# A change to a kernel

A Trainium2 kernel in Tile for eight cores. Each change is traced through the code before it is run; then its result is given, and at the end why.

## The inputs

From the reference program:

~~~python
D_MODEL = 1024
BATCH = 1
SEQ = 512
DEPTH = 2
D_MIX = D_MODEL
CHUNK = 128
A_GROUPS = 4
A_WIDTH = D_MIX // 4
A_HEAD = A_WIDTH // A_GROUPS
B_GROUPS = 4
B_WIDTH = D_MIX // 4
CONV_W = 3
C_HEADS = 4
C_WIDTH = D_MIX // 2
C_HEAD = C_WIDTH // C_HEADS
ROPE_BASE = 10000.0
D_PROJ = 2 * A_WIDTH + 3 * B_WIDTH + 4 * C_WIDTH
D_FF = 2816
MACARON = 0.5
EPS = 1e-6
kernel_name = "hybrid_gmlp_shortconv_retention_macaron"
_drawn_inputs = setup_float32
def setup_float32(seed: int = 0) -> dict:
    key = jax.random.key(0)
    ks = jax.random.split(key, 18)
    f32 = jnp.float32
    def w(k, shape, fan_in):
        return jax.random.normal(k, shape, f32) * (fan_in ** -0.5)
    def gain(k, shape):
        return 1.0 + 0.1 * jax.random.normal(k, shape, f32)
    return {
        "x": jax.random.normal(ks[0], (BATCH, SEQ, D_MODEL), f32),
        "ffn1_norm": gain(ks[1], (DEPTH, D_MODEL)),
        "ffn1_w_gate": w(ks[2], (DEPTH, D_MODEL, D_FF), D_MODEL),
        "ffn1_w_up": w(ks[3], (DEPTH, D_MODEL, D_FF), D_MODEL),
        "ffn1_w_down": w(ks[4], (DEPTH, D_FF, D_MODEL), D_FF),
        "mix_norm": gain(ks[5], (DEPTH, D_MODEL)),
        "w_in": w(ks[6], (DEPTH, D_MODEL, D_PROJ), D_MODEL),
        "gmlp_v_norm": gain(ks[7], (DEPTH, A_WIDTH)),
        "gmlp_w_s": w(ks[8], (DEPTH, A_GROUPS, CHUNK, CHUNK), CHUNK),
        "gmlp_b_s": 1.0 + 0.1 * jax.random.normal(ks[9], (DEPTH, A_GROUPS, CHUNK), f32),
        "conv_w": w(ks[10], (DEPTH, CONV_W, B_WIDTH), CONV_W),
        "ret_gn": gain(ks[11], (DEPTH, C_WIDTH)),
        "w_out": w(ks[12], (DEPTH, D_MIX, D_MODEL), D_MIX),
        "ffn2_norm": gain(ks[13], (DEPTH, D_MODEL)),
        "ffn2_w_gate": w(ks[14], (DEPTH, D_MODEL, D_FF), D_MODEL),
        "ffn2_w_up": w(ks[15], (DEPTH, D_MODEL, D_FF), D_MODEL),
        "ffn2_w_down": w(ks[16], (DEPTH, D_FF, D_MODEL), D_FF),
        "final_norm": gain(ks[17], (D_MODEL,)),
    }
def setup_float32(seed=0):
    import zlib
    import numpy as np
    out = dict(_drawn_inputs(seed))
    spreads = {}
    factors = {}
    for name, (base, spread) in spreads.items():
        noise = np.random.default_rng([zlib.crc32(name.encode()), seed]).standard_normal(out[name].shape)
        drawn = base * np.exp(spread * noise) if base else spread * noise
        out[name] = __import__('jax').numpy.asarray(drawn.astype(out[name].dtype))
    for name, factor in factors.items():
        out[name] = (out[name] * factor).astype(out[name].dtype)
    return out
def setup_inputs():
    return {k: jnp.asarray(v).astype(jnp.bfloat16) for k, v in setup_float32(0).items()}
~~~

## The kernel

This version passes the check below. Lines that stand in the diff are not repeated here, as marked.

~~~python
import math
import ml_dtypes
import numpy as np
import concourse.bass as bass
from concourse import mybir
BF = mybir.dt.bfloat16
F32 = mybir.dt.float32
ALU = mybir.AluOpType
ACT = mybir.ActivationFunctionType
SYNC = mybir.DependencyInfo(mybir.DependencyClass.Sync, mybir.DependencyReason.DATA)
NCORE = 8
S, D, FF = 512, 1024, 2816
FL = FF // NCORE
DEPTH = 2
NCH = 4
KT = D // 128
EPS = 1e-6
MT = [(0, 128), (128, 128), (256, 96)]
PW = 640
ALL8 = ("core_a", "core_b", "hbm")
def input_shard_spec():
    spec = {}
    for f in ("ffn1", "ffn2"):
        spec[f + "_w_gate"] = (None, None, ALL8)
        spec[f + "_w_up"] = (None, None, ALL8)
        spec[f + "_w_down"] = (None, ALL8, None)
    spec["w_in"] = (None, ALL8, None)
    return spec
def _const_bf16():
    ident = np.eye(128, dtype=np.float64)
    a = np.arange(16)
    sel = (np.arange(128)[:, None] % 16 == a[None, :]).astype(np.float64)
    shifts = []
    for i in range(2):
        m = np.zeros((128, 128))
        for t in range(128):
            s = t - 2 + i
            if s >= 0:
                m[s, t] = 1.0
        shifts.append(m)
    halos = []
    for i in range(2):
        m = np.zeros((128, 128))
        for t in range(128):
            s = t - 2 + i
            if s < 0:
                m[128 + s, t] = 1.0
        halos.append(m)
    half = 64
    inv = np.power(np.float32(10000.0), -np.arange(half, dtype=np.float32) / np.float32(half))
    ang = (np.arange(S, dtype=np.float32)[:, None] * inv[None, :]).astype(np.float64)
    cos = np.cos(ang).reshape(NCH, 128, half).transpose(1, 0, 2).reshape(128, NCH * half)
    sin = np.sin(ang).reshape(NCH, 128, half).transpose(1, 0, 2).reshape(128, NCH * half)
    cols = [ident, sel, 0.5 * sel, *shifts, *halos, np.ones((128, 1)), np.zeros((128, 1)), cos, sin]
    return np.ascontiguousarray(np.concatenate(cols, axis=1).astype(ml_dtypes.bfloat16))
def _const_f32():
    ident16 = np.zeros((128, 16))
    ident16[:16] = np.eye(16)
    ones = np.ones((128, 128))
    neghalf = np.full((128, 1), -0.5)
    return np.ascontiguousarray(np.concatenate([ident16, ones, neghalf], axis=1).astype(np.float32))
def _const_core():
    out = np.zeros((NCORE, 128, 132), dtype=np.float64)
    t = np.arange(128)
    for c in range(NCORE):
        h = c // 2
        lg = math.log1p(-(2.0 ** (-5.0 - h)))
        scale = 128.0 ** -0.5
        mask = (t[None, :] >= t[:, None]).astype(np.float64)
        out[c, :, 0:128] = mask * (scale * np.exp(-lg * (t + 1.0)))[:, None]
        out[c, :, 128] = scale * np.exp(lg * (127.0 - t))
        out[c, :, 129] = EPS / np.exp(2.0 * lg * (t + 1.0))
        out[c, :, 130] = np.exp(lg * 128.0)
        out[c, :, 131] = 4.0 * EPS
    return np.ascontiguousarray(out.astype(np.float32))
def kernel(tc, ins, outs):
    nc = tc.nc
    G = [list(range(NCORE))]
    pid = nc.sync.partition_id()
    hd = nc.sync.snap(pid // 2)
    odd = nc.sync.snap(pid % 2)
    pid_v = nc.vector.partition_id()
    cb_np, cf_np, cc_np = _const_bf16(), _const_f32(), _const_core()
    cb_d = nc.inline_tensor(cb_np, name="const_bf")
    cf_d = nc.inline_tensor(cf_np, name="const_f32")
    cc_d = nc.inline_tensor(cc_np, name="const_core")
    import contextlib
    with contextlib.ExitStack() as es:
# ... lines 89 to 98 stand in the diff
        o = 0
        ident = cb[:, 0:128]
        sel1 = cb[:, 128:144]
        selh = cb[:, 144:160]
        shift = [cb[:, 160:288], cb[:, 288:416], ident]
        halo = [cb[:, 416:544], cb[:, 544:672]]
        ones_b = cb[:, 672:673]
        cosv = cb[:, 674:674 + 256].rearrange("p (n f) -> p n f", n=NCH)
        sinv = cb[:, 930:930 + 256].rearrange("p (n f) -> p n f", n=NCH)
        ident16 = cf[0:16, 0:16]
        ones16 = cf[0:16, 16:144]
        neghalf = cf[:, 144:145]
        decay = cc[:, 0:128]
        zeta = cc[:, 128:129]
        epsc = cc[:, 129:130]
        gamc = cc[:, 130:131]
        eps4 = cc[:, 131:132]
        xs = [cst.tile([128, D], BF, name=f"xs{n}") for n in range(NCH)]
        nc.sync.dma_start(out=xs[0][:], in_=ins["x"][0, 0:128, :])
        nc.sync.dma_start(out=cb[:], in_=cb_d[:])
        nc.sync.dma_start(out=cf[:], in_=cf_d[:])
        gB = cst.tile([128, D], BF, name="gB")
        nc.sync.dma_start(out=gB[:], in_=ins["ffn1_norm"][0:1, :].to_broadcast([128, D]))
        warm = cst.tile([128, 1], F32, name="warm")
        nc.scalar.activation(warm[0:16, :], cf[0:16, 144:145], ACT.Silu)
        W = {}
        def ffn_tiles(l, f):
            W[l, f] = (
                wts.tile([128, KT, FL], BF, name=f"wg{l}{f}"),
                wts.tile([128, KT, FL], BF, name=f"wu{l}{f}"),
                wts.tile([128, 3, D], BF, name=f"wd{l}{f}"),
            )
        def ffn_loads(l, f):
            wg, wu, wd = W[l, f]
            out = []
            for nm, t in (("gate", wg), ("up", wu)):
                src = ins[f"{f}_w_{nm}"][l].rearrange("(k p) f -> p k f", p=128)
                for k in range(0, KT, 4):
                    out.append((t[:, k:k + 4, :], src[:, k:k + 4, :]))
            for j, (m0, mw) in enumerate(MT):
                out.append((wd[0:mw, j, :], ins[f"{f}_w_down"][l, m0:m0 + mw, :]))
            return out
        for l in range(DEPTH):
            for f in ("ffn1", "ffn2"):
                ffn_tiles(l, f)
        def emit_load(pair, after=None):
            d = nc.sync.dma_start(out=pair[0], in_=pair[1])
            if after is not None:
# ... lines 147 to 162 stand in the diff
            ins["mix_norm"][1], ins["ffn2_norm"][1], None,
        ]
        g8 = cst.tile([8, 6, 128], BF, name="g8")
        for i, s_ in enumerate(gsrc):
            src = ins["final_norm"][:] if s_ is None else s_
            nc.sync.dma_start(out=g8[:, i, :], in_=src.rearrange("(k p) -> k p", p=128))
        nc.sync.dma_start(out=cc[:], in_=cc_d[bass.ds(pid, 1)].rearrange("o p f -> (o p) f"))
        wraw = [None] * DEPTH
        wst = [None] * DEPTH
        win = [wts.tile([128, KT, PW], BF, name=f"win{l}") for l in range(DEPTH)]
        wout = [wts.tile([128, D], BF, name=f"wout{l}") for l in range(DEPTH)]
        wsn = [cst.tile([128, 128], BF, name=f"wsn{l}") for l in range(DEPTH)]
        wsT = [cst.tile([128, 128], BF, name=f"wsT{l}") for l in range(DEPTH)]
        bsc = [cst.tile([128, 1], BF, name=f"bsc{l}") for l in range(DEPTH)]
        bsh = [cst.tile([128, 1], F32, name=f"bsh{l}") for l in range(DEPTH)]
        vgB = [cst.tile([128, 32], BF, name=f"vgB{l}") for l in range(DEPTH)]
        cwB = [cst.tile([128, 3, 32], BF, name=f"cwB{l}") for l in range(DEPTH)]
        gnB = [cst.tile([128, 64], BF, name=f"gnB{l}") for l in range(DEPTH)]
        def mix_small_loads(l, after=None):
            def ld(o_, i_):
                emit_load((o_, i_), after)
            ld(wout[l][0:32, :], ins["w_out"][l, bass.ds(pid * 32, 32), :])
            ld(wout[l][32:64, :], ins["w_out"][l, bass.ds(pid * 32 + 256, 32), :])
            ld(wout[l][64:128, :], ins["w_out"][l, bass.ds(pid * 64 + 512, 64), :])
            ld(wsn[l][:], ins["gmlp_w_s"][l, bass.ds(hd, 1)].rearrange("o t s -> (o t) s"))
            ld(bsc[l][:], ins["gmlp_b_s"][l, bass.ds(hd, 1)].rearrange("o (t u) -> (o t) u", u=1))
            ld(vgB[l][:], ins["gmlp_v_norm"][l:l + 1, bass.ds(pid * 32, 32)].to_broadcast([128, 32]))
            ld(gnB[l][:], ins["ret_gn"][l:l + 1, bass.ds(pid * 64, 64)].to_broadcast([128, 64]))
# ... lines 191 to 197 stand in the diff
            nc.gpsimd.affine_select(
                out=wsT[l][:], in_=tmp[:], pattern=[[1, 128]], compare_op=ALU.is_ge,
                fill=0.0, base=0, channel_multiplier=-1,
            )
            nc.vector.tensor_scalar(bsh[l][:], bsc[l][:], 0.5, None, ALU.mult)
        def mix_win_load(l, after=None):
            wraw[l] = wts.tile([128, 3328], BF, name="wraw")
# ... lines 205 to 215 stand in the diff
                for s_ in range(2):
                    cp(dst[:, :, s_, :], src)
            vsrc = r[:, 2304:2816].rearrange("p (h s f) -> p h s f", s=2, f=64)
            for s_ in range(2):
                dst = t[:, :, 256 + 64 * s_:320 + 64 * s_].rearrange("p (h s) f -> p h s f", s=2)
                cp(dst[:, :, 0, :], vsrc[:, :, s_, :])
                cp(dst[:, :, 1, :], vsrc[:, :, 1 - s_, :])
            cp(t[:, :, 384:448], r[:, 2816:3328].rearrange("p (c f) -> p c f", c=8))
            cp(t[:, :, 448:480], r[:, 0:256].rearrange("p (c f) -> p c f", c=8))
            asrc = r[:, 256:512].rearrange("p (h s f) -> p h s f", s=2, f=32)
            for s_ in range(2):
                dst = t[:, :, 480 + 32 * s_:512 + 32 * s_].rearrange("p (h s) f -> p h s f", s=2)
                cp(dst[:, :, 0, :], asrc[:, :, s_, :])
                cp(dst[:, :, 1, :], asrc[:, :, 1 - s_, :])
# ... lines 230 to 238 stand in the diff
            tc.collective(
                replica_groups=G,
                shared_outs=[t[:] for t in recv + xTg + fin + win],
                sems=NS,
            )
        )
        sem_i = [0]
        def exchange(out_ap, in_ap, **kw):
            s_ = coll.sems[sem_i[0]]
# ... lines 248 to 329 stand in the diff
            nc.vector.tensor_tensor(t2[:], qk[:], sn.unsqueeze(1).to_broadcast([128, 4, 64]), ALU.mult)
            rot = act.tile([128, 2, 2, 64], BF, name="rot")
            t1v = t1[:].rearrange("p (q h) f -> p q h f", h=2)
# ... lines 333 to 387 stand in the diff
            nc.vector.scalar_tensor_tensor(z2[:], th[:], 1.0, ab[:, 0:96], ALU.add, ALU.mult)
            st2 = act.tile([128, 6], F32, name="st2")
            mv2 = act.tile([128, 2], F32, name="mv2")
            nc.vector.bn_stats(st2[:], z2[:, 32:96])
            nc.vector.bn_aggr(mv2[:], st2[:])
            ve2 = act.tile([128, 1], F32, name="ve2")
            nc.vector.tensor_scalar(ve2[:], mv2[:, 1:2], 4.0 * EPS, None, ALU.add)
            ra = act.tile([128, 1], F32, name="ra")
# ... lines 396 to 423 stand in the diff
                if j == 0:
# ... lines 425 to 439 stand in the diff
            nc.scalar.activation(sq[:], xr[:], ACT.Square)
# ... lines 441 to 446 stand in the diff
            ms = act.tile([16, 1], F32, name="ms2")
# ... lines 448 to 512 stand in the diff
~~~

## The check

Each version is built for the chip and then run in the instruction-level simulator with its race detector on. The run must end, and the outputs must be finite and agree with the reference within bounds. A version can fail by a data race, a semaphore race, a deadlock, NaN or inf, wrong values, a read of memory that it has not written, or a refusal by the build. The simulator fills memory that was never written with NaN and refuses most reads of bytes that still belong to an earlier tile. Tile gives a tile its slot at its first write; tiles of one tag take their slots in the order in which the code first writes them, while other ready work may be reordered; a deadlock over slots is found when the kernel is built.

## Change 1, to the kernel above

~~~diff
--- before.py
+++ after.py
@@ -89,10 +89,16 @@
         cst = es.enter_context(tc.sbuf_pool(name="cst", bufs=1))
         wts = es.enter_context(tc.sbuf_pool(name="wts", bufs=1))
         xch = es.enter_context(tc.sbuf_pool(name="xch", bufs=1))
-        act = es.enter_context(tc.sbuf_pool(name="act", bufs=2))
-        pmm = es.enter_context(tc.psum_pool(name="pmm", bufs=4))
+        xrp = es.enter_context(tc.sbuf_pool(name="xrp", bufs=2))
+        big = es.enter_context(tc.sbuf_pool(name="big", bufs=2))
+        act = es.enter_context(tc.sbuf_pool(name="act", bufs=3))
+        pmm = es.enter_context(tc.psum_pool(name="pmm", bufs=3))
         pdn = es.enter_context(tc.psum_pool(name="pdn", bufs=2))
-        psm = es.enter_context(tc.psum_pool(name="psm", bufs=2))
+        pss = es.enter_context(tc.psum_pool(name="pss", bufs=1))
+        pmx = es.enter_context(tc.psum_pool(name="pmx", bufs=1))
+        ptp = es.enter_context(tc.psum_pool(name="ptp", bufs=1))
+        EN = mybir.EngineType
+        es.enter_context(tc.manual_schedule(engines={EN.PE, EN.Activation, EN.DVE, EN.Pool}))
         cb = cst.tile([128, cb_np.shape[1]], BF, name="cb")
         cf = cst.tile([128, cf_np.shape[1]], F32, name="cf")
         cc = cst.tile([128, 132], F32, name="cc")
@@ -147,16 +153,14 @@
                 tc.add_manual_dep(d.ins, after.ins.name, SYNC, reason="pace")
             return d
         first = ffn_loads(0, "ffn1")
-        for p_ in first[:2]:
+        def load_x(n):
+            nc.sync.dma_start(out=xs[n][:], in_=ins["x"][0, n * 128:(n + 1) * 128, :])
+        for p_ in first[:4]:
             emit_load(p_)
-        for n in range(1, 2):
-            nc.sync.dma_start(out=xs[n][:], in_=ins["x"][0, n * 128:(n + 1) * 128, :])
-        for p_ in first[2:4]:
-            emit_load(p_)
-        for n in range(2, NCH):
-            nc.sync.dma_start(out=xs[n][:], in_=ins["x"][0, n * 128:(n + 1) * 128, :])
+        load_x(1)
         for p_ in first[4:]:
             emit_load(p_)
+        load_x(2)
         gT = cst.tile([128, 6, KT], BF, name="gT")
         gsrc = [
             ins["mix_norm"][0], ins["ffn2_norm"][0], ins["ffn1_norm"][1],
@@ -191,7 +195,7 @@
             for i in range(3):
                 ld(cwB[l][:, i, :], ins["conv_w"][l, i:i + 1, bass.ds(pid * 32, 32)].to_broadcast([128, 32]))
         def mix_small_prep(l):
-            pt = psm.tile([128, 128], BF, name="pt", tag="sm")
+            pt = ptp.tile([128, 128], BF, name="pt", tag="tp")
             nc.tensor.transpose(pt[:], wsn[l][:], ident)
             tmp = act.tile([128, 128], BF, name="wstmp")
             nc.scalar.mul(tmp[:], pt[:], 0.5)
@@ -205,11 +209,12 @@
             wst[l] = wts.tile([128, NCORE, PW], BF, name="wst")
             for j in range(2):
                 emit_load((wraw[l][:, j * 1664:(j + 1) * 1664], ins["w_in"][l, :, j * 1664:(j + 1) * 1664]), after)
-        def mix_win_stage(l):
+        def mix_win_stage_parts(l):
             r, t = wraw[l], wst[l]
             eng = nc.gpsimd
+            parts = []
             def cp(o_, i_):
-                eng.tensor_copy(o_, i_)
+                parts.append(lambda: eng.tensor_copy(o_, i_))
             for j, base in ((0, 1280), (128, 1792)):
                 src = r[:, base:base + 512].rearrange("p (h f) -> p h f", h=4)
                 dst = t[:, :, j:j + 128].rearrange("p (h s) f -> p h s f", s=2)
@@ -230,9 +235,10 @@
             for j in range(3):
                 cp(t[:, :, 544 + 32 * j:576 + 32 * j],
                    r[:, 512 + 256 * j:768 + 256 * j].rearrange("p (c f) -> p c f", c=8))
+            return parts
         recv = [xch.tile([128, D], BF, name=f"recv{n}") for n in range(NCH)]
         xTg = [xch.tile([128, NCORE, KT, 16], BF, name=f"xTg{n}") for n in range(NCH)]
-        fin = [xch.tile([128, D], BF, name=f"fin{n}") for n in range(NCH)]
+        fin = xs
         NBLK = 3 * DEPTH
         NS = 2 * NCH * NBLK + DEPTH
         coll = es.enter_context(
@@ -248,82 +254,154 @@
             sem_i[0] += 1
             inc = coll.remote_dma_broadcast_einops(out_ap, in_ap, remote_sem=s_, **kw)
             coll.wait_inc(s_, inc, acquire=[out_ap])
+        now = [0.0]
+        tasks = []
+        locks = set()
+        last_mm = [None]
+        def spawn(gen, ready, lock=None, prio=0):
+            tasks.append([ready, len(tasks), gen, lock])
+        def run_segment(t):
+            tasks.remove(t)
+            _, order, gen, lock = t
+            if lock is not None:
+                locks.add(lock)
+            try:
+                dur, delay, nlock = next(gen)
+            except StopIteration:
+                return
+            now[0] += dur
+            tasks.append([now[0] + delay, order, gen, nlock])
+        def drain_ready(until=None):
+            while True:
+                lim = now[0] if until is None else until
+                c = [t for t in tasks if t[0] <= lim and not (t[3] is not None and t[3] in locks)]
+                if not c:
+                    if until is not None:
+                        now[0] = max(now[0], until)
+                    return
+                t = min(c, key=lambda q: (q[0], q[1]))
+                now[0] = max(now[0], t[0])
+                run_segment(t)
+        def main(dur):
+            now[0] += dur
+            drain_ready()
         xT0 = [xch.tile([128, KT, 128], BF, name=f"xT0{n}") for n in range(NCH)]
         xres = [None] * NCH
         selown = cst.tile([128, 16], BF, name="selown")
         nc.vector.tensor_copy(selown[:], cb[:, bass.ds(pid_v * 16, 16)])
+        xready = {}
         def init_chunk(n):
-            junk = act.tile([128, D], BF, name="junk")
+            junk = big.tile([128, D], BF, name="junk", tag="ini0")
             ss = act.tile([128, 1], F32, name="ss")
             nc.scalar.activation(junk[:], xs[n][:], ACT.Square, accum_out=ss[:])
+            xg = big.tile([128, D], BF, name="xg0")
+            nc.vector.tensor_tensor(xg[:], xs[n][:], gB[:], ALU.mult)
             ms = act.tile([128, 1], F32, name="ms")
             nc.vector.tensor_scalar(ms[:], ss[:], 1.0 / D, EPS, ALU.mult, ALU.add)
             rs = act.tile([128, 1], F32, name="rs")
             nc.gpsimd.tensor_tensor(rs[:], ms[:], neghalf, ALU.pow)
-            xn = act.tile([128, D], BF, name="xn0")
-            nc.vector.scalar_tensor_tensor(xn[:], xs[n][:], rs[:], gB[:], ALU.mult, ALU.mult)
+            yield 0.0, 2.2, None
+            xn = big.tile([128, D], BF, name="xn0")
+            nc.vector.tensor_scalar(xn[:], xg[:], rs[:], None, ALU.mult)
+            yield 0.0, 0.5, None
             pt = pmm.tile([128, KT, 128], BF, name="pt0", tag="mm")
             for k in range(KT):
                 nc.tensor.transpose(pt[:, k, :], xn[:, k * 128:(k + 1) * 128], ident)
             nc.scalar.copy(xT0[n][:, 0:4, :], pt[:, 0:4, :])
             nc.vector.tensor_copy(xT0[n][:, 4:8, :], pt[:, 4:8, :])
+            yield 0.5, 0.6, None
+            xready[0, n] = now[0]
         def init_res(n):
-            pr = psm.tile([128, 128], F32, name="pr", tag="sm")
+            pr = pss.tile([128, 160], F32, name="ps", tag="ss")
             for k in range(KT):
                 nc.tensor.matmul(pr[:, k * 16:(k + 1) * 16], xs[n][:, k * 128:(k + 1) * 128], selown[:],
                                  start=True, stop=True)
-            t = act.tile([128, 128], F32, name=f"xres{n}")
-            nc.vector.tensor_copy(t[:], pr[:])
+            t = xrp.tile([128, 128], F32, name=f"xres{n}")
+            nc.vector.tensor_copy(t[:], pr[:, 0:128])
             xres[n] = t
+            locks.discard("S")
+            yield 0.2, 0.0, None
+        def gains():
+            pgt = ptp.tile([128, 6, KT], BF, name="pgt", tag="tp")
+            for i in range(6):
+                nc.tensor.transpose(pgt[:, i, :], g8[:, i, :], ident[0:8, 0:8])
+            nc.vector.tensor_copy(gT[:], pgt[:])
+            yield 0.2, 0.0, None
         def xT_k(b, n, k):
             if b == 0:
                 return xT0[n][:, k, :]
             return xTg[n][:, :, k, :]
+        def send_partial(b, n, ob):
+            exchange(recv[n][:], ob[:], rearrange="R (S a) f -> S (R a) f")
+            spawn(reduce_norm(b, n), now[0] + 1.5, "S")
         def ffn(b, n, l, f):
             wg, wu, wd = W[l, f]
             pg = pmm.tile([128, 3, 128], F32, name="pg", tag="mm")
+            for j, (m0, mw) in enumerate(MT):
+                for k in range(KT):
+                    last_mm[0] = nc.tensor.matmul(pg[0:mw, j, :], wg[:, k, m0:m0 + mw], xT_k(b, n, k),
+                                                  start=(k == 0), stop=(k == KT - 1))
+                if j == 2:
+                    sg = act.tile([128, 3, 128], BF, name="sg")
+                    nc.scalar.activation(sg[:, 0:2, :], pg[:, 0:2, :], ACT.Silu)
+                    nc.scalar.activation(sg[0:96, 2, :], pg[0:96, 2, :], ACT.Silu)
+                main(0.45)
             pu = pmm.tile([128, 3, 128], F32, name="pu", tag="mm")
-            mark = None
-            for t, w in ((pg, wg), (pu, wu)):
-                for j, (m0, mw) in enumerate(MT):
-                    for k in range(KT):
-                        mm = nc.tensor.matmul(t[0:mw, j, :], w[:, k, m0:m0 + mw], xT_k(b, n, k),
-                                              start=(k == 0), stop=(k == KT - 1))
-                        if mark is None:
-                            mark = mm
-            sg = act.tile([128, 3, 128], BF, name="sg")
-            nc.scalar.activation(sg[:, 0:2, :], pg[:, 0:2, :], ACT.Silu)
-            nc.scalar.activation(sg[0:96, 2, :], pg[0:96, 2, :], ACT.Silu)
+            for j, (m0, mw) in enumerate(MT):
+                for k in range(KT):
+                    last_mm[0] = nc.tensor.matmul(pu[0:mw, j, :], wu[:, k, m0:m0 + mw], xT_k(b, n, k),
+                                                  start=(k == 0), stop=(k == KT - 1))
+                if j < 2:
+                    main(0.45)
+            now[0] += 0.45
+            spawn(ffn_down(b, n, sg, pu, wd), now[0] - 1.0)
+            drain_ready()
+        def ffn_down(b, n, sg, pu, wd):
             h = act.tile([128, 3, 128], BF, name="h")
             nc.vector.tensor_tensor(h[:, 0:2, :], sg[:, 0:2, :], pu[:, 0:2, :], ALU.mult)
             nc.vector.tensor_tensor(h[0:96, 2, :], sg[0:96, 2, :], pu[0:96, 2, :], ALU.mult)
-            ob = act.tile([128, D], BF, name="ob")
+            yield 0.0, 1.0, None
+            ob = big.tile([128, D], BF, name="ob")
             for j in range(2):
                 pd = pdn.tile([128, 512], F32, name="pd", tag="dn")
                 for kk, (m0, mw) in enumerate(MT):
-                    nc.tensor.matmul(pd[:], h[0:mw, kk, :], wd[0:mw, kk, j * 512:(j + 1) * 512],
-                                     start=(kk == 0), stop=(kk == 2))
+                    last_mm[0] = nc.tensor.matmul(pd[:], h[0:mw, kk, :], wd[0:mw, kk, j * 512:(j + 1) * 512],
+                                                  start=(kk == 0), stop=(kk == 2))
                 if j == 0:
                     nc.vector.tensor_copy(ob[:, 0:512], pd[:])
                 else:
                     nc.scalar.copy(ob[:, 512:1024], pd[:])
-            exchange(recv[n][:], ob[:], rearrange="R (S a) f -> S (R a) f")
-            return mark
+            yield 1.3, 0.6, None
+            send_partial(b, n, ob)
         state = {}
         def mixer(b, n, l):
             pa = pmm.tile([128, 448], F32, name="pa", tag="mm")
+            lhs = [xTg[n][:].rearrange("p R k r -> p (R k r)").rearrange("p (r k) -> p r k", k=KT)[:, :, k]
+                   for k in range(KT)]
+            for k in range(KT):
+                last_mm[0] = nc.tensor.matmul(pa[:], lhs[k], win[l][:, k, 0:448], start=(k == 0), stop=(k == KT - 1))
+                if k % 2 == 1 and k < KT - 1:
+                    main(0.38)
+            now[0] += 0.38
+            spawn(mix_ret(b, n, l, pa), now[0] - 1.0)
+            drain_ready()
             pb = pmm.tile([128, 192], F32, name="pb", tag="mm")
-            mark = None
             for k in range(KT):
-                lhs = xTg[n][:].rearrange("p R k r -> p (R k r)").rearrange("p (r k) -> p r k", k=KT)[:, :, k]
-                mm = nc.tensor.matmul(pa[:], lhs, win[l][:, k, 0:448], start=(k == 0), stop=(k == KT - 1))
-                mark = mark or mm
-                nc.tensor.matmul(pb[:], lhs, win[l][:, k, 448:640], start=(k == 0), stop=(k == KT - 1))
+                last_mm[0] = nc.tensor.matmul(pb[:], lhs[k], win[l][:, k, 448:640], start=(k == 0), stop=(k == KT - 1))
+            now[0] += 0.64
+            spawn(mix_ab(b, n, l, pb), now[0] - 1.0)
+            drain_ready()
+        def mix_ret(b, n, l, pa):
             y = act.tile([128, 128], BF, name="y")
+            state["y", n] = y
             cs = cosv[:, n, :]
             sn = sinv[:, n, :]
             qk = act.tile([128, 4, 64], BF, name="qk")
             nc.scalar.copy(qk[:], pa[:, 0:256].rearrange("p (a f) -> p a f", f=64))
+            vb = act.tile([128, 128], BF, name="vb")
+            nc.scalar.copy(vb[:], pa[:, 256:384])
+            sgg = act.tile([128, 64], BF, name="sgg")
+            nc.scalar.activation(sgg[:], pa[:, 384:448], ACT.Silu)
             t1 = act.tile([128, 4, 64], BF, name="t1")
             t2 = act.tile([128, 4, 64], BF, name="t2")
             nc.vector.tensor_tensor(t1[:], qk[:], cs.unsqueeze(1).to_broadcast([128, 4, 64]), ALU.mult)
@@ -333,55 +411,67 @@
             t2v = t2[:].rearrange("p (q h) f -> p q h f", h=2)
             nc.vector.tensor_tensor(rot[:, :, 0, :], t1v[:, :, 0, :], t2v[:, :, 1, :], ALU.subtract)
             nc.vector.tensor_tensor(rot[:, :, 1, :], t1v[:, :, 1, :], t2v[:, :, 0, :], ALU.add)
-            pT = pmm.tile([128, 2, 128], BF, name="pT", tag="mm")
+            if n < NCH - 1:
+                vz = act.tile([128, 128], BF, name="vz")
+                nc.vector.tensor_scalar(vz[:], vb[:], zeta, None, ALU.mult)
+            sg2 = act.tile([128, 64], BF, name="sg2")
+            nc.gpsimd.tensor_tensor(sg2[:], sgg[:], gnB[l][:], ALU.mult)
+            yield 0.0, 2.3, None
+            pT = ptp.tile([128, 2, 128], BF, name="pT", tag="tp")
             for q in range(2):
                 nc.tensor.transpose(pT[:, q, :], rot[:, q, :, :], ident)
             qkT = act.tile([128, 2, 128], BF, name="qkT")
             nc.scalar.copy(qkT[:], pT[:])
-            vb = act.tile([128, 128], BF, name="vb")
-            nc.scalar.copy(vb[:], pa[:, 256:384])
-            sgg = act.tile([128, 64], BF, name="sgg")
-            nc.scalar.activation(sgg[:], pa[:, 384:448], ACT.Silu)
-            nc.gpsimd.tensor_tensor(sgg[:], sgg[:], gnB[l][:], ALU.mult)
-            psc = psm.tile([128, 128], F32, name="psc", tag="sm")
-            nc.tensor.matmul(psc[:], qkT[:, 1, :], qkT[:, 0, :], start=True, stop=True)
+            yield 0.12, 0.6, "mx"
+            mx = pmx.tile([128, 448], F32, name="mx", tag="mx")
+            state["mx", n] = mx
+            nc.tensor.matmul(mx[:, 0:128], qkT[:, 1, :], qkT[:, 0, :], start=True, stop=True)
             scm = act.tile([128, 128], BF, name="scm")
-            nc.vector.tensor_tensor(scm[:], psc[:], decay, ALU.mult)
-            pr = psm.tile([128, 128], F32, name="pret", tag="sm")
-            nc.tensor.matmul(pr[:], scm[:], vb[:], start=True, stop=(n == 0))
+            nc.vector.tensor_tensor(scm[:], mx[:, 0:128], decay, ALU.mult)
+            yield 0.06, 0.5, None
+            pr = mx[:, 128:256]
+            nc.tensor.matmul(pr, scm[:], vb[:], start=True, stop=(n == 0))
             if n > 0:
-                nc.tensor.matmul(pr[:], qkT[:, 0, :], state["bf"][:], start=False, stop=True)
+                nc.tensor.matmul(pr, qkT[:, 0, :], state["bf"][:], start=False, stop=True)
             if n < NCH - 1:
-                vz = act.tile([128, 128], BF, name="vz")
-                nc.vector.tensor_scalar(vz[:], vb[:], zeta, None, ALU.mult)
-                pk = pmm.tile([128, 128], F32, name="pk", tag="mm")
-                nc.tensor.matmul(pk[:], rot[:, 1, :, :], vz[:], start=True, stop=True)
-                sf = act.tile([128, 128], F32, name="sf")
-                if n == 0:
-                    nc.vector.tensor_copy(sf[:], pk[:])
-                else:
-                    nc.vector.scalar_tensor_tensor(sf[:], state["f"][:], gamc, pk[:], ALU.mult, ALU.add)
-                sb_ = act.tile([128, 128], BF, name="sbf")
-                nc.scalar.copy(sb_[:], sf[:])
-                state["f"], state["bf"] = sf, sb_
+                nc.tensor.matmul(mx[:, 256:384], rot[:, 1, :, :], vz[:], start=True, stop=True)
             st = act.tile([128, 6], F32, name="st")
             mv = act.tile([128, 2], F32, name="mv")
-            nc.vector.bn_stats(st[:], pr[:])
+            nc.vector.bn_stats(st[:], pr)
             nc.vector.bn_aggr(mv[:], st[:])
             ve = act.tile([128, 1], F32, name="ve")
             nc.vector.tensor_scalar(ve[:], mv[:, 1:2], epsc, None, ALU.add)
             rc = act.tile([128, 1], F32, name="rc")
             nc.gpsimd.tensor_tensor(rc[:], ve[:], neghalf, ALU.pow)
             yt = act.tile([128, 64], F32, name="yt")
-            nc.vector.scalar_tensor_tensor(yt[:], pr[:, 0:64], mv[:, 0:1], sgg[:], ALU.subtract, ALU.mult)
+            nc.vector.scalar_tensor_tensor(yt[:], mx[:, 128:192], mv[:, 0:1], sg2[:], ALU.subtract, ALU.mult)
+            if n < NCH - 1:
+                sf = act.tile([128, 128], F32, name="sf")
+                if n == 0:
+                    nc.vector.tensor_copy(sf[:], mx[:, 256:384])
+                else:
+                    nc.vector.scalar_tensor_tensor(sf[:], state["f"][:], gamc, mx[:, 256:384], ALU.mult, ALU.add)
+                sb_ = act.tile([128, 128], BF, name="sbf")
+                nc.scalar.copy(sb_[:], sf[:])
+                state["f"], state["bf"] = sf, sb_
+            yield 0.2, 1.7, None
+            nc.vector.tensor_scalar(y[:, 64:128], yt[:], rc[:], None, ALU.mult)
+            state["yc", n] = True
+            finish_mix(b, n, l)
+        def mix_ab(b, n, l, pb):
             ab = act.tile([128, 192], BF, name="ab")
             nc.scalar.copy(ab[:], pb[:])
             x2 = act.tile([128, 96], BF, name="x2")
             nc.scalar.activation(x2[:], pb[:, 0:96], ACT.Square)
+            z = act.tile([128, 32], BF, name="z")
+            nc.vector.tensor_tensor(z[:], ab[:, 128:160], ab[:, 160:192], ALU.mult)
             t3 = act.tile([128, 96], BF, name="t3")
             nc.vector.tensor_scalar(t3[:], x2[:], 0.044715, 1.0, ALU.mult, ALU.add)
             t4 = act.tile([128, 96], BF, name="t4")
             nc.vector.tensor_tensor(t4[:], t3[:], ab[:, 0:96], ALU.mult)
+            z3 = act.tile([128, 3, 32], BF, name="z3")
+            nc.vector.tensor_tensor(z3[:], z[:].unsqueeze(1).to_broadcast([128, 3, 32]), cwB[l][:], ALU.mult)
+            yield 0.0, 2.2, None
             th = act.tile([128, 96], BF, name="th")
             nc.scalar.activation(th[:], t4[:], ACT.Tanh, scale=math.sqrt(2.0 / math.pi))
             z2 = act.tile([128, 96], F32, name="z2")
@@ -396,28 +486,39 @@
             nc.gpsimd.tensor_tensor(ra[:], ve2[:], neghalf, ALU.pow)
             vn = act.tile([128, 32], F32, name="vn")
             nc.vector.scalar_tensor_tensor(vn[:], z2[:, 32:64], mv2[:, 0:1], vgB[l][:], ALU.subtract, ALU.mult)
+            yield 0.0, 1.9, None
+            while ("mx", n) not in state:
+                yield 0.0, 0.1, None
+            mx = state["mx", n]
             vnb = act.tile([128, 32], BF, name="vnb")
             nc.vector.tensor_scalar(vnb[:], vn[:], ra[:], None, ALU.mult)
-            psv = psm.tile([128, 64], F32, name="psv", tag="sm")
-            nc.tensor.matmul(psv[:, 0:32], wsT[l][:], vnb[:], start=True, stop=True)
-            z = act.tile([128, 32], BF, name="z")
-            nc.vector.tensor_tensor(z[:], ab[:, 128:160], ab[:, 160:192], ALU.mult)
-            z3 = act.tile([128, 3, 32], BF, name="z3")
-            nc.vector.tensor_tensor(z3[:], z[:].unsqueeze(1).to_broadcast([128, 3, 32]), cwB[l][:], ALU.mult)
+            nc.tensor.matmul(mx[:, 384:416], wsT[l][:], vnb[:], start=True, stop=True)
             terms = [(shift[i], z3[:, i, :]) for i in range(3)]
             if n > 0:
                 terms += [(halo[i], state["z3"][:, i, :]) for i in range(2)]
             for i, (m_, v_) in enumerate(terms):
-                nc.tensor.matmul(psv[:, 32:64], m_, v_, start=(i == 0), stop=(i == len(terms) - 1))
+                nc.tensor.matmul(mx[:, 416:448], m_, v_, start=(i == 0), stop=(i == len(terms) - 1))
             state["z3"] = z3
-            nc.vector.scalar_tensor_tensor(y[:, 0:32], psv[:, 0:32], bsh[l][:], z2[:, 0:32], ALU.add, ALU.mult)
-            nc.vector.tensor_tensor(y[:, 32:64], psv[:, 32:64], ab[:, 96:128], ALU.mult)
-            nc.vector.tensor_scalar(y[:, 64:128], yt[:], rc[:], None, ALU.mult)
-            pyT = psm.tile([128, 128], BF, name="pyT", tag="sm")
+            y = state["y", n]
+            nc.vector.scalar_tensor_tensor(y[:, 0:32], mx[:, 384:416], bsh[l][:], z2[:, 0:32], ALU.add, ALU.mult)
+            nc.vector.tensor_tensor(y[:, 32:64], mx[:, 416:448], ab[:, 96:128], ALU.mult)
+            yield 0.2, 0.3, None
+            state["yab", n] = True
+            finish_mix(b, n, l)
+        def finish_mix(b, n, l):
+            if not (state.get(("yc", n)) and state.get(("yab", n))):
+                return
+            locks.discard("mx")
+            for k_ in ("yc", "yab", "mx"):
+                del state[k_, n]
+            spawn(mix_out(b, n, l, state["y", n]), now[0] + 0.3)
+        def mix_out(b, n, l, y):
+            pyT = ptp.tile([128, 128], BF, name="pyT", tag="tp")
             nc.tensor.transpose(pyT[:], y[:], ident)
             yT = act.tile([128, 128], BF, name="yT")
             nc.vector.tensor_copy(yT[:], pyT[:])
-            ob = act.tile([128, D], BF, name="ob")
+            yield 0.06, 0.4, None
+            ob = big.tile([128, D], BF, name="ob")
             for j in range(2):
                 pd = pdn.tile([128, 512], F32, name="pd", tag="dn")
                 nc.tensor.matmul(pd[:], yT[:], wout[l][:, j * 512:(j + 1) * 512], start=True, stop=True)
@@ -425,15 +526,15 @@
                     nc.vector.tensor_copy(ob[:, 0:512], pd[:])
                 else:
                     nc.scalar.copy(ob[:, 512:1024], pd[:])
-            exchange(recv[n][:], ob[:], rearrange="R (S a) f -> S (R a) f")
-            return mark
+            yield 0.43, 0.6, None
+            send_partial(b, n, ob)
         def reduce_norm(b, n):
             sel = sel1 if b % 3 == 1 else selh
-            ps = psm.tile([128, 160], F32, name="ps", tag="sm")
+            ps = pss.tile([128, 160], F32, name="ps", tag="ss")
             for k in range(KT):
                 nc.tensor.matmul(ps[:, k * 16:(k + 1) * 16], recv[n][:, k * 128:(k + 1) * 128], sel,
                                  start=True, stop=True)
-            xr = act.tile([128, 128], F32, name=f"xres{n}")
+            xr = xrp.tile([128, 128], F32, name=f"xres{n}")
             nc.vector.tensor_tensor(xr[:], ps[:, 0:128], xres[n][:], ALU.add)
             xres[n] = xr
             sq = act.tile([128, 128], BF, name="sq")
@@ -441,6 +542,7 @@
             xg = act.tile([128, KT, 16], F32, name="xg")
             nc.gpsimd.tensor_tensor(xg[:], xr[:].rearrange("p (k r) -> p k r", r=16),
                                     gT[:, b, :].unsqueeze(2).to_broadcast([128, KT, 16]), ALU.mult)
+            yield 0.2, 0.9, None
             for k in range(KT):
                 nc.tensor.matmul(ps[0:16, 128:129], sq[:, k * 16:(k + 1) * 16], ones_b,
                                  start=(k == 0), stop=(k == KT - 1))
@@ -448,65 +550,74 @@
             nc.vector.tensor_scalar(ms[:], ps[0:16, 128:129], 1.0 / D, EPS, ALU.mult, ALU.add)
             rs = act.tile([16, 1], F32, name="rs2")
             nc.gpsimd.tensor_tensor(rs[:], ms[:], neghalf[0:16, :], ALU.pow)
+            yield 0.1, 1.2, None
             dg = act.tile([16, 16], F32, name="dg")
             nc.vector.tensor_scalar(dg[:], ident16, rs[:], None, ALU.mult)
+            yield 0.0, 0.25, None
             nc.tensor.matmul(ps[:, 144:160], ones16, dg[:], start=True, stop=True)
             xn = act.tile([128, KT, 16], BF, name="xn")
             xo = xn[:]
             if b % 3 == 0:
                 xo = xn[:].rearrange("p k r -> p (k r)").rearrange("p (r k) -> p k r", k=KT)
             nc.vector.tensor_tensor(xo, xg[:], ps[:, 144:160].unsqueeze(1).to_broadcast([128, KT, 16]), ALU.mult)
+            locks.discard("S")
             if b < NBLK - 1:
+                yield 0.05, 0.5, None
                 exchange(xTg[n][:], xn[:], repeat="R p k r -> S p R k r")
+                xready[b + 1, n] = now[0] + 1.6
                 return
+            yield 0.05, 0.3, None
             pf = pmm.tile([16, D], BF, name="pf", tag="mm")
             for k in range(KT):
                 nc.tensor.transpose(pf[:, k * 128:(k + 1) * 128], xn[:, k, :], ident)
-            fo = act.tile([16, D], BF, name="fo")
+            fo = big.tile([16, D], BF, name="fo", tag="ini0")
             nc.scalar.copy(fo[:, 0:512], pf[:, 0:512])
             nc.vector.tensor_copy(fo[:, 512:1024], pf[:, 512:1024])
+            yield 0.4, 0.6, None
             exchange(fin[n][:], fo[:], repeat="R a f -> S (R a) f")
             nc.sync.dma_start(out=outs[0][0, n * 128:(n + 1) * 128, :], in_=fin[n][:])
+        def win_task(l):
+            for fn in mix_win_stage_parts(l):
+                fn()
+                yield 0.0, 0.35, None
+            exchange(win[l][:], wst[l][:], rearrange="R p S c -> S p R c")
+            winready[l] = now[0] + 4.5
+            yield 0.0, 0.5, None
+            mix_small_prep(l)
+        winready = {}
+        def load_task(pieces, gap):
+            for p_ in pieces:
+                p_(last_mm[0])
+                yield 0.0, gap, None
+        mix_win_load(0)
+        load_x(3)
+        mix_small_loads(0)
         for n in range(NCH):
-            init_chunk(n)
-        pgt = psm.tile([128, 6, KT], BF, name="pgt", tag="sm")
-        for i in range(6):
-            nc.tensor.transpose(pgt[:, i, :], g8[:, i, :], ident[0:8, 0:8])
-        nc.vector.tensor_copy(gT[:], pgt[:])
-        mix_win_load(0)
-        mix_small_loads(0)
-        mix_win_stage(0)
+            spawn(init_chunk(n), [3.0, 8.5, 12.0, 13.0][n])
+        spawn(gains(), 12.0)
         for n in range(NCH):
-            init_res(n)
-        pending = {}
-        for j, p_ in enumerate(ffn_loads(0, "ffn2")):
-            pending.setdefault(1 + j // 2, []).append(p_)
-        for j, p_ in enumerate(ffn_loads(1, "ffn1")):
-            pending.setdefault(6 + j // 2, []).append(p_)
-        for j, p_ in enumerate(ffn_loads(1, "ffn2")):
-            pending.setdefault(12 + j // 2, []).append(p_)
-        step = 0
+            spawn(init_res(n), [7.0, 11.0, 14.5, 15.0][n], "S")
+        spawn(win_task(0), 15.5)
+        def ld(p_):
+            return lambda mm: emit_load(p_, mm)
+        later = [ld(p_) for p_ in ffn_loads(0, "ffn2")]
+        later += [lambda mm: mix_win_load(1, mm), lambda mm: mix_small_loads(1, mm)]
+        later += [ld(p_) for p_ in ffn_loads(1, "ffn1")]
+        later += [ld(p_) for p_ in ffn_loads(1, "ffn2")]
+        spawn(load_task(later, 2.6), 22.0)
+        spawn(win_task(1), 48.0)
         for b in range(NBLK):
             l, w = divmod(b, 3)
             for n in range(NCH):
+                def can_start():
+                    t_ = xready.get((b, n), 1e9)
+                    return max(t_, winready.get(l, 1e9)) if w == 1 else t_
+                while can_start() > now[0]:
+                    t_ = [t[0] for t in tasks if not (t[3] is not None and t[3] in locks)]
+                    drain_ready(max(min(t_ + [can_start()]), now[0]))
                 if w == 1:
-                    mark = mixer(b, n, l)
+                    mixer(b, n, l)
                 else:
-                    mark = ffn(b, n, l, "ffn1" if w == 0 else "ffn2")
-                for p_ in pending.get(step, []):
-                    emit_load(p_, mark)
-                if step == 0:
-                    exchange(win[0][:], wst[0][:], rearrange="R p S c -> S p R c")
-                    mix_small_prep(0)
-                if step == 4:
-                    mix_win_load(1, mark)
-                    mix_small_loads(1, mark)
-                    mix_win_stage(1)
-                if step == 7:
-                    exchange(win[1][:], wst[1][:], rearrange="R p S c -> S p R c")
-                    mix_small_prep(1)
-                if step >= 1:
-                    pb_, pn_ = divmod(step - 1, NCH)
-                    reduce_norm(pb_, pn_)
-                step += 1
-        reduce_norm(NBLK - 1, NCH - 1)
+                    ffn(b, n, l, "ffn1" if w == 0 else "ffn2")
+        while tasks:
+            drain_ready(min(t[0] for t in tasks if not (t[3] is not None and t[3] in locks)))
~~~

### Trace

1. The hunks, in order.
 - Pools: `act` goes to 3 bufs. New SBUF pools `xrp` and `big` have 2 each. PSUM becomes `pmm` 3, `pdn` 2, `pss`, `pmx`, `ptp` 1 each. `manual_schedule` covers PE, Activation, DVE and Pool.
 - Loads of `xs` are reordered; `load_x(3)` moves later.
 - `pt` moves to tag `tp`; window staging becomes a list of closures.
 - `fin = xs`.
 - A build-time clock (`now`, `tasks`, `locks`) decides emission order.
 - `init_chunk`, `init_res`, `ffn`, `mixer` and `reduce_norm` become generators. `mx` packs four products in one bank.
 - The driver spawns tasks at fixed times and paces loads at 2.6.

2. Space. PSUM banks are 3+2+1+1+1 = 8. The largest tiles: `pt0` 8·128·2 = 2048 bytes, `pf` 2048, `mx` 448·4 = 1792, `pg` 1536; each fits a bank.
 SBUF per partition: `wts` 69632+6656+10240+20480+4096 = 111104; `xch` without `fin` 24576; `cst` about 17500; `xrp` 4·2·512 = 4096; `big` 4 tags·2·2048 = 16384; `act` about 10400·3 = 31200. The sum is near 204900, against about 208 KiB = 212992 usable by the Trainium skill's SBUF page. It fits by about 8 KB.

3. Can a one-buffer tag deadlock? With four engines in emission order, it is safe if a new tile is not written before the old one's last access is emitted.
 - `ptp`: `pT`, `pyT`, `pgt` and `pt` are each written and evacuated with no `yield` between.
 - `pss`: users carry lock `"S"`. `reduce_norm` holds it until `locks.discard("S")`, which follows its last `ps` read; `init_res` discards after its copy.
 - `pmx`: `mix_ret` yields `0.12, 0.6, "mx"`, so the segment creating `mx` takes the lock. `finish_mix` drops it only when both `yc` and `yab` are set, both after the last reads of `mx`. `mix_ab` spins on `("mx", n)`, and that key is deleted at the end, so layer 1 does not meet the stale tile.
 No cycle appears here.

4. Multi-buffer tags. `pmm` holds 3. During `pg`, `main` may run an `init_chunk`, whose `pt0` is born and evacuated in one segment. `pa` and `pu` are consumed by tasks with ready time `now[0] - 1.0`, so the next `drain_ready()` emits them.
 `xg0` has 2: chunks start at 3.0, 8.5, 12, 13, and chunk 1's reader is ready near 11, before chunk 3 writes. `rot` and `z3` have 3: mixer 3 begins at least 3·2.16 = 6.5 after mixer 0, while mixer 0 finishes with `rot` some 4 after its spawn. `z3[0]` is last read by `mix_ab` 1, before mixer 3's first segment on these times. `ob` has 2, and each is sent 0.6 after it is written.

5. Do the accumulation groups in `mx` clobber each other? The PSUM page says a first matmul clears written-bits over the whole bank, not data. The retention pair (`start=True, stop=(n == 0)`, then `start=False`) is adjacent on PE in one segment. The `416:448` group of three to five matmuls is also adjacent. No start falls inside an open group, and closed results keep their bytes. PE writing `384:416` while DVE reads `128:256` is a same-bank pair within one tile, which the framework serializes. Closed.

6. Operands. `sf` takes `state["f"]` from SBUF and `mx[:, 256:384]`: one PSUM input. `yt` takes `mx` and `sg2`: one. `xg` and `sg2` on GpSimd touch SBUF only. Legal.

7. `fin = xs`: can a peer's final broadcast land in `xs[n]` while this core still reads it? The readers are the Square, the `xg` product and the `init_res` matmuls. The first two feed `xT0`, then `recv` partials, which every core's block 0 needs; `init_res` feeds `xres`, then this core's `xTg` broadcast. A peer's last `fo` stands behind five later exchanges with this core. `xs[3]` is loaded by `load_x(3)` before `init_chunk(3)` is spawned. `recv` and `xTg` reuse close by the same chain: a peer's next write needs this core's output computed from the old bytes.

8. Semaphores. `NS` = 2·4·6+2 = 50. Uses: 24 partials, 20 `xTg`, 4 `fin`, 2 `win` = 50. Each index serves once.

9. Emission before first read, first trips. Clock: `init_chunk(0)` at 3.0, 5.2, 5.7, done 6.8. `ffn(0,0)` runs 6.8 to 9.7 with `init_res(0)` inside. Its down segment runs at 10.7, moving the clock to 12.0. The drain then emits `init_chunk` 1, `init_res(1)`, `init_chunk(2)`, and `gains` (ready 12.0). The send is ready at 12.6 and `reduce_norm(0,0)` 1.5 later, so `gT` is written first. `last_mm` is set well before `load_task` at 22.

10. `wraw[1]`: piece 7 of `later` is due at 22+7·2.6 = 40.2 plus lateness; `win_task(1)` starts at 48. Lateness would have to exceed 7.8 over eight steps; about 0.3 to 0.5 each gives 2.4 to 4. Closed by estimate. `wraw` and `wst` have one buffer, but `win_task(0)` (from 15.5, some twenty steps of 0.35) has emitted its reads and exchange by then. `mix_small_loads(1)` follows at piece 8, before `mix_small_prep(1)`.

11. Tightest case: `wd` of layer 1 `ffn1`, pieces 13 to 15, the last due at 22+15·2.6 = 61, with lateness 65 to 67. When does block 3 first read it? Block 0 ends near 28. Window 0 is ready near 29. A mixer chunk costs 2.16 plus about 1.4 of interleaved work, so the block ends near 44, and the long mix chain stalls block 2 until about 46. An ffn chunk costs 2.7+1.3+0.35, so block 3 begins near 63, and its down product comes about 5 later, near 68. The load is first, by a small margin. The gate and up pieces (9 to 12, by about 58) have more room. Layer 1 `ffn2` is due by about 87 against block 5 near 98.

12. Closures: `cp` binds `o_` and `i_` per call, and `ld(p_)` binds per call. The end loop always has an unlocked task, since a lock holder is requeued with lock `None`. The Python side holds.

13. Forecast: a pass. No certain fault was found. The riskiest new access is the read of `wd` in `ffn_down(3, 0)`, closed by `spawn(load_task(later, 2.6), 22.0)` only through build-clock arithmetic. Were that margin lost, it would be a read of unwritten memory. The shared bank `mx` is closed by the `"mx"` lock.

Verdict before the run: it passes the check (chance of passing: 74 in 100).

### Result

The version passed the check.

## Why change 1 passed

A near version deadlocked:

~~~text
concourse.bass_interp.DeadlockException: Deadlock detected!
Tile z3_1007 (needed by I-1008, InstTensorTensor from kernel.py::472) is waiting for a slot of tag 'z3' (without tag= or offset=, a tile's tag is its name) of pool 'act' (bufs=2); all of that tag's slots are held by z3_795, z3_874.
If the tiles on a line above must be live at the same time, raise bufs= for their tag or give some of them another tag.
Core 0, ins I-1009, InstTensorScalarPtr from kernel.py::457 deadlocked waiting for instruction I-1008, InstTensorTensor from kernel.py::472 to start in instruction I-1009
[cut]
~~~

From that version to this one (the hunks that bear on the fault; 9 others are left out):

~~~diff
--- before.py
+++ after.py
@@ -90,5 +90,7 @@
         wts = es.enter_context(tc.sbuf_pool(name="wts", bufs=1))
         xch = es.enter_context(tc.sbuf_pool(name="xch", bufs=1))
-        act = es.enter_context(tc.sbuf_pool(name="act", bufs=2))
+        xrp = es.enter_context(tc.sbuf_pool(name="xrp", bufs=2))
+        big = es.enter_context(tc.sbuf_pool(name="big", bufs=2))
+        act = es.enter_context(tc.sbuf_pool(name="act", bufs=3))
         pmm = es.enter_context(tc.psum_pool(name="pmm", bufs=3))
         pdn = es.enter_context(tc.psum_pool(name="pdn", bufs=2))
@@ -238,5 +239,5 @@
         recv = [xch.tile([128, D], BF, name=f"recv{n}") for n in range(NCH)]
         xTg = [xch.tile([128, NCORE, KT, 16], BF, name=f"xTg{n}") for n in range(NCH)]
-        fin = [xch.tile([128, D], BF, name=f"fin{n}") for n in range(NCH)]
+        fin = xs
         NBLK = 3 * DEPTH
         NS = 2 * NCH * NBLK + DEPTH
@@ -291,8 +292,8 @@
         xready = {}
         def init_chunk(n):
-            junk = act.tile([128, D], BF, name="junk")
+            junk = big.tile([128, D], BF, name="junk", tag="ini0")
             ss = act.tile([128, 1], F32, name="ss")
             nc.scalar.activation(junk[:], xs[n][:], ACT.Square, accum_out=ss[:])
-            xg = act.tile([128, D], BF, name="xg0")
+            xg = big.tile([128, D], BF, name="xg0")
             nc.vector.tensor_tensor(xg[:], xs[n][:], gB[:], ALU.mult)
             ms = act.tile([128, 1], F32, name="ms")
@@ -570,5 +571,5 @@
             for k in range(KT):
                 nc.tensor.transpose(pf[:, k * 128:(k + 1) * 128], xn[:, k, :], ident)
-            fo = act.tile([16, D], BF, name="fo")
+            fo = big.tile([16, D], BF, name="fo", tag="ini0")
             nc.scalar.copy(fo[:, 0:512], pf[:, 0:512])
             nc.vector.tensor_copy(fo[:, 512:1024], pf[:, 512:1024])
@@ -593,5 +598,5 @@
         for n in range(NCH):
             spawn(init_res(n), [7.0, 11.0, 14.5, 15.0][n], "S")
-        spawn(win_task(0), 19.0)
+        spawn(win_task(0), 15.5)
         def ld(p_):
             return lambda mm: emit_load(p_, mm)
~~~

The place most likely to break is a tile of `act` whose last reader is emitted late, because under `manual_schedule` each listed engine follows emission order. `z3` is the clearest: `mix_ab` writes it in its first segment, and it is read two yields later by the shift matmuls and, through `state["z3"]`, by the next chunk's `halo` matmuls. So a chunk's `z3` stays live until the next chunk's third segment, if there is a next chunk, has been emitted. The line that keeps this right is `act = es.enter_context(tc.sbuf_pool(name="act", bufs=3))`.

The near version had `bufs=2` there. Its message says `z3_1007` waits for a slot of tag `z3` while `z3_795` and `z3_874` hold both. DVE was asked for a third `z3` before the instructions that free the oldest. I-1009, named from another line of the code, waits for I-1008 to start. Which later reader closes the cycle is not named in the message; in the printed code `z3` is read only by the `mx[:, 416:448]` matmuls, and the last readers of any chunk's tile but the last chunk's are the next chunk's `halo` terms.

Three copies cost SBUF, which the same edit recovers: the [128, D] tiles move to `big` with 2 buffers, `xres` to `xrp`, and `fin = xs` removes four tiles. The earlier `win_task(0)` also changes the build clock, and nine hunks are not shown; which change alone suffices is not run.

On a chip. No chip run of this version is shown, and a pass in the simulator leaves that open.

The trace in hindsight. The forecast was right. Step 4 held the deciding check, `z3` at three buffers, but on estimated times.

Step 1 is false in two places. `ffn` and `mixer` do not become generators: they stay plain functions that spawn the generators `ffn_down`, `mix_ret` and `mix_ab`. And `mx` packs five products, not four: columns 0:128, 128:256, 256:384, 384:416 and 416:448.

Step 2's numbers stand on a recount: `big` has the tags `ini0`, `xg0`, `xn0` and `ob`, and `xch` without `fin` is `recv` 8192, `xTg` 8192 and `xT0` 8192. Its list of the largest PSUM tiles leaves out `pd`, 512·4 = 2048 bytes, which also fits a bank.

Steps 4, 9, 10 and 11 rest on a hand-run build clock. The pass settles their doubts for this schedule: no slot cycle, and no unwritten `wd` read. Step 2's `act` and `cst` sums were approximate; the build accepted the space.

To carry over. When emission order is fixed by hand and work is interleaved, count for each tag the tiles written before the oldest one's last reader is emitted, including a reader in the next chunk, and compare that with `bufs`.
